# A change to a kernel

A Trainium2 kernel in Tile. Each change is traced through the code before it is run; then its result is given, and at the end why.

## The inputs

From the reference program:

~~~python
D_MODEL = 1024
BATCH = 1
SEQ = 256
DEPTH = 2
CONV_CH = 512
N_HEADS = 8
HEAD_DIM = 64
ATTN_CH = N_HEADS * HEAD_DIM
D_MIX = CONV_CH + ATTN_CH
D_IN = 2 * CONV_CH + 3 * ATTN_CH
CONV_K = 31
GRID_W = 64
WIN_R = 8
WIN_C = 16
Q_CB = 16
N_CB = GRID_W // Q_CB
BAND_C = Q_CB + WIN_C
D_FF = 2816
N_EXPERTS = 8
TOP_K = 2
D_FF_EXPERT = 3584
MOE_BLK = 128
N_DENSE = (DEPTH + 1) // 2
N_MOE = DEPTH // 2
D_PLE = 256
LN_EPS = 1e-5
DEEPNORM_ALPHA = (2.0 * DEPTH) ** 0.25
DEEPNORM_BETA = (8.0 * DEPTH) ** -0.25
CTX_LEN = 256
ATT_HEADS = 8
ATT_KV_HEADS = 2
ATT_HEAD_DIM = 64
ATT_WIDTH = ATT_HEADS * ATT_HEAD_DIM
KV_WIDTH = ATT_KV_HEADS * ATT_HEAD_DIM
WINDOW = 128
BLOCK = 128
ROPE_BASE = 10000.0
M_HEADS = 4
M_HEAD_DIM = 128
M_WIDTH = M_HEADS * M_HEAD_DIM
CONV_K_2 = 5
CHUNK = 128
N_DIR = 2
MIX_WIDTH = ATT_WIDTH + M_WIDTH
EPS = 1e-6
IN_COLS = 2 * ATT_WIDTH + 2 * KV_WIDTH + 5 * M_WIDTH + 2 * N_DIR * M_HEADS
_drawn_inputs = setup_inputs
def setup_inputs(seed=0):
    out = dict(first_inputs(seed))
    for name, value in second_inputs(seed + 1).items():
        if name != "x":
            out[name + "_2"] = value
    return out
def setup_inputs(seed=0):
    import zlib
    import numpy as np
    out = dict(_drawn_inputs(seed))
    spreads = {}
    factors = {'b_in': 4.811,
     'conv_b': 4.771,
     'conv_ln_g': 8.0,
     'conv_ln_b': 8.0,
     'rpb': 8.0,
     'ple_gate_b': 8.0,
     'b_ada_2': 5.401,
     'norm_g_2': 8.0,
     'conv_b_2': 176.654,
     'sink_2': 8.0,
     'head_g_2': 8.0,
     'final_g_2': 23.657}
    for name, (base, spread) in spreads.items():
        noise = np.random.default_rng([zlib.crc32(name.encode()), seed]).standard_normal(out[name].shape)
        drawn = base * np.exp(spread * noise) if base else spread * noise
        out[name] = __import__('jax').numpy.asarray(drawn.astype(out[name].dtype))
    for name, factor in factors.items():
        out[name] = (out[name] * factor).astype(out[name].dtype)
    return out
~~~

## The kernel

This version passes the check below. Parts that the changes do not touch are left out, as marked.

~~~python
import math
from contextlib import ExitStack, contextmanager
import numpy as np
import concourse.bass as bass
import concourse.tile as tile
from concourse import mybir
from concourse.bass import ds
F32 = mybir.dt.float32
F32R = mybir.dt.float32r
BF = mybir.dt.bfloat16
I32 = mybir.dt.int32
AF = mybir.ActivationFunctionType
ALU = mybir.AluOpType
AX = mybir.AxisListType.X
PSUM = bass.MemoryType.PSUM
P = 128
T = 256
D = 1024
DEPTH = 2
ALPHA = (2.0 * DEPTH) ** 0.25
NEG = -1e30
CAPS = [256, 128, 128, 128, 128, 64, 64, 64]
FF = 2816
FE = 3584
NE = 8
# ... lines 26 to 84 left out
        packs.append(np.concatenate(cols, axis=1))
# ... lines 86 to 100 left out
COL_AT = {}
def _columns(inp):
    parts, off = [], 0
    def add(name, v):
        nonlocal off
        parts.append(v)
        COL_AT[name] = off
        off += v.shape[1]
    def vec(name, v):
        add(name, np.ascontiguousarray(np.asarray(v).reshape(-1, P).T))
# ... lines 111 to 132 left out
class Kern:
    def __init__(self, ctx, tc, A, out, dump=None, upto=None):
        self.ctx, self.tc, self.nc, self.A, self.out = ctx, tc, tc.nc, A, out
        self.dump = dump or (lambda *a: None)
        self.upto = upto
        e = ctx.enter_context
        self.cst = e(tc.tile_pool(name="cst", bufs=1))
        self.sm = e(tc.tile_pool(name="sm", bufs=4))
        self.ps = e(tc.tile_pool(name="ps", bufs=1, space=PSUM))
    @contextmanager
    def phase(self, name, nraw, nhl, nx, nrow):
        self.nraw, self.nhl, self.nx, self.nrow = nraw, nhl, nx, nrow
        with self.tc.tile_pool(name="wp" + name, bufs=1) as self.wp, self.tc.tile_pool(name="big" + name, bufs=1) as self.big:
            yield
    def bank(self, tag, name):
        bufs = {"a": 4, "b": 2, "c": 2}[tag]
        return self.ps.tile([P, 512], F32, name=name, tag=tag, bufs=bufs)
    def small(self, shape, name, dt=F32):
        return self.sm.tile(shape, dt, name=name, tag=name)
    def C(self, name):
        which, o, n = CONST_AT[name]
        return (self.const2 if which else self.const)[:, o:o + n]
    def col(self, name, k, n=1):
        o = COL_AT[name] + k
        return self.cols[:, o:o + n]
    def wraw(self, src, k, n, rows=None):
        t = self.wp.tile([P, 2048], F32, name="wraw", tag="wraw", bufs=self.nraw)
        v = t[:, :k * n].rearrange("p (k n) -> p k n", n=n)
        self.nc.sync.dma_start(v, src)
        return v
    def wsplit(self, raw, k, n):
        nc = self.nc
        hi = self.wp.tile([P, 2048], F32R, name="whi", tag="whi", bufs=self.nhl)[:, :k * n].rearrange("p (k n) -> p k n", n=n)
        lo = self.wp.tile([P, 2048], F32R, name="wlo", tag="wlo", bufs=self.nhl)[:, :k * n].rearrange("p (k n) -> p k n", n=n)
        step = max(1, 1024 // n)
        for a in range(0, k, step):
            b = min(k, a + step)
            nc.scalar.activation(hi[:, a:b], raw[:, a:b], AF.Copy)
            nc.vector.tensor_sub(lo[:, a:b], raw[:, a:b], hi[:, a:b])
        return hi, lo
    def wload(self, w2d, k0, kn, c0, n):
        src = w2d[k0 * P:(k0 + kn) * P, c0:c0 + n].rearrange("(k p) n -> p k n", p=P)
        raw = self.wraw(src, kn, n)
        return self.wsplit(raw, kn, n)
    def mm3(self, ps, ahi, alo, bhi, blo, start, stop):
        mm = self.nc.tensor.matmul
        mm(ps, ahi, bhi, start=start, stop=False)
        mm(ps, ahi, blo, start=False, stop=False)
        mm(ps, alo, bhi, start=False, stop=stop)
    def split(self, hi, lo, src, hi_engine="act"):
        if hi_engine == "act":
            self.nc.scalar.activation(hi, src, AF.Copy)
        else:
            self.nc.vector.tensor_copy(hi, src)
        self.nc.vector.tensor_sub(lo, src, hi)
    def rsqrt(self, v, n, name, pool=None):
# ... lines 189 to 191 left out
        else:
            y, t = pool.tile([P, n], F32, name=name + "_y"), pool.tile([P, n], F32, name=name + "_t")
        nc.vector.tensor_scalar(t.bitcast(I32), v.bitcast(I32), 1, None, op0=ALU.logical_shift_right)
        nc.vector.tensor_scalar(y.bitcast(I32), t.bitcast(I32), -1.0, float(0x5F3759DF), op0=ALU.mult, op1=ALU.add)
        for _ in range(3):
# ... lines 197 to 200 left out
    def row(self, v, n=1024):
        t = self.big.tile([P, n], F32, name="row", tag=f"row{n}", bufs=self.nrow if n == 1024 else 1)
        self.nc.gpsimd.dma_start(t, bass.AP(tensor=v.tensor, offset=v.offset, ap=[[0, P], [1, n]]))
        return t
    def setup(self):
        nc, A = self.nc, self.A
        self.x_in = self.xp.tile([P, 2, D], F32, name="xin", tag="z", bufs=2)
        for t in range(2):
            nc.sync.dma_start(self.x_in[:, t], A["x"][0, t * P:(t + 1) * P])
        self.const = self.cst.tile(list(CONST.shape), F32, name="const")
        _, o, n = CONST_AT["ident"]
        nc.scalar.dma_start(self.const[:, o:o + n], A["consts"][:, o:o + n])
        self.cols = self.cst.tile(list(A["cols"].shape), F32, name="cols")
        nc.scalar.dma_start(self.cols, A["cols"])
        nc.scalar.dma_start(self.const[:, n:], A["consts"][:, n:])
        self.wr = self.cst.tile([P, 8, 8], F32, name="wr")
        nc.scalar.dma_start(self.wr, A["w_router"][0].rearrange("(k p) e -> p k e", p=P))
        self.ident = self.C("ident")
        self.ones = self.cst.tile([P, P], F32, name="ones")
        nc.vector.memset(self.ones, 1.0)
        self.om = self.cst.tile([P, P], F32, name="om")
        nc.vector.memset(self.om, 1.0 / 512)
        self.identb = self.cst.tile([P, P], BF, name="identb")
        nc.vector.tensor_copy(self.identb, self.ident)
        self.mb = self.cst.tile([P, 2, P], BF, name="mb")
        nc.vector.tensor_copy(self.mb[:, 0], self.C("m_le"))
        nc.vector.tensor_copy(self.mb[:, 1], self.C("m_ge"))
    def ln_hat(self, z, xhat):
        nc = self.nc
        st = self.small([P, 2, 6], "ln_st")
        for s in range(2):
            nc.vector.bn_stats(st[:, s], z[:, s * 512:(s + 1) * 512])
        mv = self.small([P, 2], "ln_mv")
        nc.vector.bn_aggr(mv, st)
        v = self.small([P, 1], "ln_v")
        nc.vector.tensor_scalar(v, mv[:, 1:2], 1e-5, None, op0=ALU.add)
        r = self.rsqrt(v, 1, "ln")
        nc.vector.tensor_scalar(xhat, z, mv[:, 0:1], r, op0=ALU.subtract, op1=ALU.mult)
    def to_T(self, xhat, gcol, bcol, keep=False):
        nc = self.nc
        hi = self.big.tile([P, 8, T], F32R, name="xhi", tag="xhi", bufs=self.nx)
        lo = self.big.tile([P, 8, T], F32R, name="xlo", tag="xlo", bufs=self.nx)
        full = self.keep_pool.tile([P, 8, T], F32, name="xfull") if keep else None
        for j in range(4):
# ... lines 245 to 249 left out
            f = full[:, 2 * j:2 * j + 2] if keep else self.big.tile([P, 2, T], F32, name="xTf", tag="xTf")
# ... lines 251 to 257 left out
    def affine_rows(self, h, g, b):
        nc = self.nc
        gr, br = self.row(g), self.row(b)
        for t in range(2):
            nc.vector.tensor_mul(h[:, t], h[:, t], gr)
            nc.vector.tensor_add(h[:, t], h[:, t], br)
    def wstat(self, ps, hi, lo, xhi, xlo, kk, k, start, stop, cols):
        mm = self.nc.tensor.matmul
        mm(ps, hi[:, kk, cols], xhi[:, k], start=start, stop=False)
        mm(ps, hi[:, kk, cols], xlo[:, k], start=False, stop=False)
        mm(ps, lo[:, kk, cols], xhi[:, k], start=False, stop=stop)
    def gemm_T(self, w2d, c0, n, xhi, xlo, evict, tag="a"):
        for p0 in range(0, n, 256):
            pn = min(256, n - p0)
            hi, lo = self.wload(w2d, 0, 8, c0 + p0, pn)
            pt = self.bank(tag, "gT")
            for bb in range(pn // P):
                ps = pt[:, bb * 256:(bb + 1) * 256]
                for k in range(8):
                    self.wstat(ps, hi, lo, xhi, xlo, k, k, k == 0, k == 7, slice(bb * P, (bb + 1) * P))
                evict(p0 // P + bb, ps)
    def gemm_tok(self, w2d, c0, n, xhi, xlo, evict, tag="a", K=8):
        pts = [self.bank(tag, "gk") for _ in range(2)]
        per = 2048 // n
# ... lines 282 to 292 left out
    def ln_T(self, z, g, b, gname, bname, keep=False, T_=True):
        for t in range(2):
            self.ln_hat(z[:, t], z[:, t])
        r = (None, None, None)
        if T_:
            r = self.to_T(z, lambda k: self.col(gname, k), lambda k: self.col(bname, k), keep)
        self.affine_rows(z, g, b)
        return r
    def first(self):
        nc, A, tc = self.nc, self.A, self.tc
        h = self.x_in
        hi, lo, _ = self.ln_T(h, A["ln_in_g"], A["ln_in_b"], "ln_in_g", "ln_in_b")
        self.dump("h0", h)
        for i in range(DEPTH):
            mhi, mlo = self.mixer(i, hi, lo)
            z = self.xp.tile([P, 2, D], F32, name="z1", tag="z", bufs=2)
# ... lines 309 to 311 left out
            for n in range(2):
                def ev(t, ps, n=n):
                    nc.vector.tensor_add(z[:, t, n * 512:(n + 1) * 512], ps, h[:, t, n * 512:(n + 1) * 512])
                self.gemm_tok(A["w_out"][i], n * 512, 512, mhi, mlo, ev)
            h = z
            with tc.tile_pool(name=f"route{i}", bufs=1) as self.keep_pool:
# ... lines 318 to 320 left out
            z = self.xp.tile([P, 2, D], F32, name="z2", tag="z", bufs=2)
# ... lines 322 to 332 left out
    def mixer(self, i, hi, lo):
        nc, A, tc = self.nc, self.A, self.tc
        w = A["w_in"][i]
        mhi = self.big.tile([P, 8, T], F32R, name="mhi", tag="xhi", bufs=2)
        mlo = self.big.tile([P, 8, T], F32R, name="mlo", tag="xlo", bufs=2)
        with tc.tile_pool(name=f"mix{i}", bufs=1) as mp:
            bias = mp.tile([P, 2, 8, 128], F32, name="bias")
# ... lines 340 to 343 left out
            sig = mp.tile([P, 4, T], F32, name="sig")
            u = mp.tile([P, 4, T + 30], F32, name="u", tag="u")
            nc.gpsimd.memset(u, 0.0)
            q = mp.tile([P, 4, T], F32, name="q")
            k = mp.tile([P, 4, T], F32, name="k")
            vb = mp.tile([P, 4, 512], F32, name="vb")
            vrow = mp.tile([P, 512], F32, name="vrow")
# ... lines 351 to 357 left out
            y = mp.tile([P, 4, T], F32, name="y")
# ... lines 359 to 370 left out
            v = mp.tile([P, 2, 512], F32, name="v", tag="sig")
# ... lines 372 to 382 left out
            sq = mp.tile([P, 4, T], F32, name="sq", tag="u")
# ... lines 384 to 387 left out
            var = mp.tile([P, T], F32, name="var")
# ... lines 389 to 396 left out
            for jp in range(2):
                s = mp.tile([P, 8, 128], F32, name="s", bufs=2)
# ... lines 399 to 414 left out
                nc.vector.tensor_reduce(mx, s, axis=AX, op=ALU.max, negate=True)
                sums = self.small([P, 8], "asum")
                for h in range(8):
                    nc.scalar.activation(s[:, h], s[:, h], AF.Exp, bias=mx[:, h:h + 1], accum_out=sums[:, h:h + 1])
                nc.vector.reciprocal(sums, sums)
                nc.vector.tensor_mul(s, s, sums[:, :, None].to_broadcast([P, 8, 128]))
                pT = mp.tile([P, 8, P], F32, name="pT")
# ... lines 422 to 433 left out
                for b in range(4):
                    src = po[:, b * P:(b + 1) * P].rearrange("p (j r c) -> p r j c", j=2, r=4)
                    dst = lambda tl: tl[:, 4 + b].rearrange("p (r j c) -> p r j c", r=4, j=4)[:, :, jp * 2:jp * 2 + 2]
                    nc.scalar.activation(dst(mhi), src, AF.Copy)
                    nc.vector.tensor_sub(dst(mlo), src, dst(mhi))
# ... lines 439 to 441 left out
    def ple(self, i, hi, lo, h, z):
        nc, A, tc = self.nc, self.A, self.tc
        with tc.tile_pool(name=f"ple{i}", bufs=1) as pp:
            pt_in = pp.tile([P, 2, 256], F32, name="p_in")
# ... lines 446 to 450 left out
            phi = pp.tile([P, 2, T], F32R, name="phi")
            plo = pp.tile([P, 2, T], F32R, name="plo")
            self.split(phi.rearrange("p k t -> p (k t)"), plo.rearrange("p k t -> p (k t)"), pt)
            e = pp.tile([P, 2, D], F32, name="e")
            gb = self.row(A["ple_gate_b"][i])
            for n in range(2):
                sl = slice(n * 512, (n + 1) * 512)
                def ev(t, ps):
                    nc.vector.tensor_add(e[:, t, sl], ps, gb[:, sl])
                    nc.scalar.activation(e[:, t, sl], e[:, t, sl], AF.Sigmoid)
                self.gemm_tok(A["ple_gate_w"][i], n * 512, 512, hi, lo, ev)
                def ev2(t, ps):
                    nc.vector.tensor_mul(e[:, t, sl], ps, e[:, t, sl])
                    nc.vector.scalar_tensor_tensor(z[:, t, sl], h[:, t, sl], ALPHA, e[:, t, sl],
                                                   op0=ALU.mult, op1=ALU.add)
                self.gemm_tok(A["ple_w"][i], n * 512, 512, phi, plo, ev2, K=2)
    def ffn_pass(self, pool, w1, w3, w2, hi, lo, nff, evict):
        nc = self.nc
        acc = [[self.bank("a", "acc") for _ in range(2)] for _ in range(2)]
        nchunk = nff // 256
        prev = None
        def down(c, ghi, glo, b0):
            whi, wlo = self.wsplit(self.wraw(w2(c * 2, 2), 2, 1024), 2, 1024)
            for kk in range(2):
                f = c * 2 + kk
                for t in range(2):
                    for n in range(2):
                        self.mm3(acc[t][n], ghi[:, b0 + kk, t * P:(t + 1) * P], glo[:, b0 + kk, t * P:(t + 1) * P],
                                 whi[:, kk, n * 512:(n + 1) * 512], wlo[:, kk, n * 512:(n + 1) * 512],
                                 start=(f == 0), stop=(f == nff // P - 1))
        for c in range(nchunk):
            ws = [self.wsplit(self.wraw(w(c * 256, 256), 8, 256), 8, 256) for w in (w1, w3)]
            if c % 2 == 0:
                ghi = pool.tile([P, 4, T], F32R, name="ghi", bufs=2)
                glo = pool.tile([P, 4, T], F32R, name="glo", bufs=2)
            for bb in range(2):
                b = c % 2 * 2 + bb
                pt = self.bank("b", "hps")
                for m in range(2):
                    for k in range(8):
                        wh, wl = ws[m]
                        self.wstat(pt[:, m * 256:(m + 1) * 256], wh, wl, hi, lo, k, k, k == 0, k == 7,
                                   slice(bb * P, (bb + 1) * P))
                s = pool.tile([P, T], F32, name="silu", bufs=2)
                nc.scalar.activation(s, pt[:, :256], AF.Silu)
                g = pool.tile([P, T], F32, name="gg", bufs=2)
                nc.vector.tensor_mul(g, s, pt[:, 256:])
                self.split(ghi[:, b], glo[:, b], g)
            if prev is not None:
                down(*prev)
            prev = (c, ghi, glo, c % 2 * 2)
        down(*prev)
        for t in range(2):
            for n in range(2):
                evict(t, n, acc[t][n])
    def ffn(self, hi, lo, z):
        nc, A = self.nc, self.A
        with self.tc.tile_pool(name="ffn", bufs=1) as pool:
            def up(w):
                return lambda c0, n: w[0][:, c0:c0 + n].rearrange("(k p) n -> p k n", p=P)
            def w2(f, kn):
                return A["ffn_w2"][0][f * P:(f + kn) * P].rearrange("(k p) n -> p k n", p=P)
            def ev(t, n, ps):
                sl = slice(n * 512, (n + 1) * 512)
                nc.vector.tensor_add(z[:, t, sl], z[:, t, sl], ps)
            self.ffn_pass(pool, up(A["ffn_w1"]), up(A["ffn_w3"]), w2, hi, lo, FF, ev)
    def router(self, full):
        nc = self.nc
        rt = self.keep_pool
        lg = rt.tile([P, 2, 8], F32, name="lg")
# ... lines 521 to 525 left out
        V = nc.vector
        lt8 = self.C("lt8").rearrange("p (a b) -> p a b", a=8)
        eid = self.C("eid")
        c1 = rt.tile([P, 2, 8, 8], F32, name="c1")
        c2 = rt.tile([P, 2, 8, 8], F32, name="c2")
        rank = rt.tile([P, 2, 8], F32, name="rank")
# ... lines 532 to 538 left out
        sel = rt.tile([P, 2, 8], F32, name="sel")
        V.tensor_scalar(sel, rank, 1.0, None, op0=ALU.is_le)
        pt = self.bank("c", "ppos")
        mm = nc.tensor.matmul
        before = self.C("before")
# ... lines 544 to 548 left out
        place = rt.tile([P, 2, 8], F32, name="place")
        V.scalar_tensor_tensor(place, pt[:, :16].rearrange("p (t e) -> p t e", t=2), 1.0, sel, op0=ALU.add, op1=ALU.mult)
        cnt = rt.tile([P, 8], F32, name="cnt")
        V.tensor_copy(cnt, pt[:, 16:24])
        d1 = rt.tile([P, 8, 8], F32, name="d1")
        d2 = rt.tile([P, 8, 8], F32, name="d2")
# ... lines 555 to 559 left out
        at = rt.tile([P, 8], F32, name="at")
        V.tensor_reduce(at, d1, axis=AX, op=ALU.add)
        oh = rt.tile([P, 8, 8], F32, name="oh")
        V.tensor_tensor(oh, at[:, None, :].to_broadcast([P, 8, 8]), eid[:, :, None].to_broadcast([P, 8, 8]), op=ALU.is_equal)
        V.tensor_mul(d1, oh, eid[:, None, :].to_broadcast([P, 8, 8]))
        ordf = rt.tile([P, 8], F32, name="ordf")
        V.tensor_reduce(ordf, d1, axis=AX, op=ALU.add)
        ordi = rt.tile([P, 8], I32, name="ordi")
# ... lines 568 to 570 left out
        cs = rt.tile([P, 8], F32, name="cs")
        V.tensor_reduce(cs, d2, axis=AX, op=ALU.add)
        V.tensor_sub(cs, cs, self.C("caps"))
        ovf = rt.tile([P, 1], F32, name="ovf")
        V.tensor_reduce(ovf, cs, axis=AX, op=ALU.max)
        V.tensor_scalar(ovf, ovf, 0.0, None, op0=ALU.max)
        self.ovi = self.cst.tile([P, 1], I32, name="ovi")
        V.tensor_copy(self.ovi, ovf)
        v1 = rt.tile([P, 2], F32, name="v1")
        V.tensor_reduce(v1, lg, axis=AX, op=ALU.max)
        m1 = rt.tile([P, 2, 8], F32, name="m1")
        m2 = rt.tile([P, 2, 8], F32, name="m2")
        V.tensor_scalar(m1, rank, 0.0, None, op0=ALU.is_equal)
        V.tensor_scalar(m2, rank, 1.0, None, op0=ALU.is_equal)
        lm = rt.tile([P, 2, 8], F32, name="lm")
        V.tensor_mul(lm, lg, m2)
        v2 = rt.tile([P, 2], F32, name="v2")
# ... lines 588 to 596 left out
        self.place = self.cst.tile([P, 2, 8], F32, name="places")
        self.gate = self.cst.tile([P, 2, 8], F32, name="gates")
# ... lines 599 to 606 left out
    def moe(self, _, h, z):
        nc, A, tc = self.nc, self.A, self.tc
        self.h, self.z = h, z
        with tc.tile_pool(name="moe", bufs=1) as mp:
            self.mp = mp
            for p in range(8):
                self.expert(p, 0, CAPS[p])
            ov = nc.values_load(self.ovi[0:1, 0:1], min_val=0, max_val=256)
            with tc.If(ov > 0):
                for p in (1, 2, 5, 6):
                    self.expert(p, CAPS[p], 128)
    def w_up(self, name, p, c0, n, k0=0, kn=8):
        w = self.A[name][0]
        return w[ds(self.ex[p], 1), k0 * P:(k0 + kn) * P, c0:c0 + n].rearrange("o (k p) n -> p (o k) n", p=P)
    def w_down(self, p, f, kn):
        return self.A["moe_w2"][0][ds(self.ex[p], 1), f * P:(f + kn) * P].rearrange("o (k p) n -> p (o k) n", p=P)
    def gather(self, p, s0, cap):
        nc, mp = self.nc, self.mp
        wide = max(cap, P)
        oh = mp.tile([P, 2, 256], F32, name="oh", bufs=2)[:, :, :wide]
        iota = self.C("iota2") if cap == 64 else self.C("iota")[:, s0:s0 + cap]
        for t in range(2):
            nc.vector.tensor_scalar(oh[:, t], iota, self.place[:, t, p:p + 1], None, op0=ALU.is_equal)
        if cap == 64:
            xs = mp.tile([P, 8, 64], F32, name="xs", bufs=2)
        else:
            xh = self.big.tile([P, 8, T], F32R, name="xeh", tag="xhi", bufs=2)[:, :, :cap]
            xl = self.big.tile([P, 8, T], F32R, name="xel", tag="xlo", bufs=2)[:, :, :cap]
        per = 512 // cap
        for j in range(8 // per):
            pt = self.bank("c", "pg")
            for jj in range(per):
                k = j * per + jj
                for t in range(2):
                    nc.tensor.matmul(pt[:, jj * cap:(jj + 1) * cap], self.h[:, t, k * P:(k + 1) * P], oh[:, t, :cap],
                                     start=(t == 0), stop=(t == 1))
            v = pt.rearrange("p (k s) -> p k s", s=cap)
            sl = slice(j * per, (j + 1) * per)
            if cap == 64:
                nc.scalar.activation(xs[:, sl], v, AF.Copy)
            else:
                nc.scalar.activation(xh[:, sl], v, AF.Copy)
                nc.vector.tensor_sub(xl[:, sl], v, xh[:, sl])
        ohT = mp.tile([P, 2, T], F32, name="ohT", bufs=2)
        gs = mp.tile([P, 2], F32, name="gs", bufs=2)
        pt = self.bank("c", "pgT")
        for s in range(wide // P):
            for t in range(2):
                nc.tensor.transpose(pt[:, s * 256 + t * P:s * 256 + (t + 1) * P], oh[:, t, s * P:(s + 1) * P], self.ident)
        nc.scalar.activation(ohT[:, :wide // P], pt[:, :wide * 2].rearrange("p (s t) -> p s t", t=T), AF.Copy)
        pt = self.bank("c", "pgs")
        for s in range(wide // P):
            for t in range(2):
                nc.tensor.matmul(pt[:, s:s + 1], oh[:, t, s * P:(s + 1) * P], self.gate[:, t, p:p + 1], start=(t == 0), stop=(t == 1))
        nc.vector.tensor_copy(gs[:, :wide // P], pt[:, :wide // P])
        return ((xs,) if cap == 64 else (xh, xl)), ohT, gs
    def add_z(self, t, n, ps):
        sl = slice(n * 512, (n + 1) * 512)
        self.nc.vector.tensor_add(self.z[:, t, sl], self.z[:, t, sl], ps)
    def expert(self, p, s0, cap):
        nc, mp = self.nc, self.mp
        x, ohT, gs = self.gather(p, s0, cap)
        mm = nc.tensor.matmul
        if cap == 256:
            yg = [mp.tile([P, D], F32, name="yg", tag="ygs", bufs=2) for _ in range(2)]
            def ev(s, n, ps):
                nc.scalar.activation(yg[s][:, n * 512:(n + 1) * 512], ps, AF.Copy, scale=gs[:, s:s + 1])
            self.ffn_pass(mp, lambda c0, n: self.w_up("moe_w1", p, c0, n), lambda c0, n: self.w_up("moe_w3", p, c0, n),
                          lambda f, kn: self.w_down(p, f, kn), x[0], x[1], FE, ev)
            for t in range(2):
                for n in range(2):
                    pt = self.bank("c", "pz")
                    for s in range(2):
                        mm(pt, ohT[:, s, t * P:(t + 1) * P], yg[s][:, n * 512:(n + 1) * 512], start=(s == 0), stop=(s == 1))
                    self.add_z(t, n, pt)
            return
        small = cap == 64
        ys = [self.bank("b", "y") for _ in range(1 if small else 2)]
        prev = None
        nchunk = FE // 512
        def down(c, g):
            pt = self.bank("c", "ptg")
            if small:
                for b in range(4):
                    nc.tensor.transpose(pt[:, b * 64:(b + 1) * 64], g[64:, b * P:(b + 1) * P], self.ident[64:, 64:])
                gT = mp.tile([P, 4, 64], F32, name="gT", bufs=2)
                nc.scalar.activation(gT, pt[:, :256].rearrange("p (b s) -> p b s", b=4), AF.Copy)
            else:
                for b in range(4):
                    nc.tensor.transpose(pt[:, b * P:(b + 1) * P], g[:, b * P:(b + 1) * P], self.ident)
                ghi = mp.tile([P, 4, P], F32R, name="eghi", tag="ghi", bufs=2)
                glo = mp.tile([P, 4, P], F32R, name="eglo", tag="glo", bufs=2)
                self.split(ghi.rearrange("p a b -> p (a b)"), glo.rearrange("p a b -> p (a b)"), pt)
            for k0 in (0, 2):
                raw = self.wraw(self.w_down(p, c * 4 + k0, 2), 2, 1024)
                if not small:
                    whi, wlo = self.wsplit(raw, 2, 1024)
                for kk in range(2):
                    f = c * 4 + k0 + kk
                    st, sp = f == 0, f == FE // P - 1
                    for n in range(2):
                        cs = slice(n * 512, (n + 1) * 512)
                        if small:
                            mm(ys[0][n * 64:(n + 1) * 64], gT[:, k0 + kk], raw[:, kk, cs], start=st, stop=sp)
                        else:
                            self.mm3(ys[n], ghi[:, k0 + kk], glo[:, k0 + kk], whi[:, kk, cs], wlo[:, kk, cs], st, sp)
        for c in range(nchunk):
            g = mp.tile([P, 512], F32, name="eg", bufs=2)
            s = mp.tile([P, 512], F32, name="es", bufs=2)
            if small:
                pt = self.bank("a", "h13")
                for kh in range(2):
                    ws = [self.wraw(self.w_up(w, p, c * 512, 512, kh * 4, 4), 4, 512) for w in ("moe_w1", "moe_w3")]
                    for kk in range(4):
                        k = kh * 4 + kk
# ... lines 722 to 725 left out
            else:
                hs = []
                for w in ("moe_w1", "moe_w3"):
                    pt = self.bank("a", "h")
                    hs.append(pt)
                    for kh in range(2):
                        raw = self.wraw(self.w_up(w, p, c * 512, 512, kh * 4, 4), 4, 512)
                        whi, wlo = self.wsplit(raw, 4, 512)
                        for kk in range(4):
                            k = kh * 4 + kk
                            self.mm3(pt, x[0][:, k], x[1][:, k], whi[:, kk], wlo[:, kk], k == 0, k == 7)
                nc.scalar.activation(s, hs[0], AF.Silu)
                nc.vector.tensor_mul(g, s, hs[1])
            if prev is not None:
                down(*prev)
            prev = (c, g)
        down(*prev)
        yg = mp.tile([P, 2, 512], F32, name="ygs", tag="ygs", bufs=2)
        if small:
            nc.scalar.activation(yg[:, 0], ys[0], AF.Copy, scale=gs[:, 0:1])
        else:
            for n in range(2):
                nc.scalar.activation(yg[:, n], ys[n], AF.Copy, scale=gs[:, 0:1])
        for t in range(2):
            for n in range(2):
                pt = self.bank("c", "pz")
                if small:
                    mm(pt, ohT[n * 64:(n + 1) * 64, 0, t * P:(t + 1) * P], yg[n * 64:(n + 1) * 64, 0], start=True, stop=True)
                else:
                    mm(pt, ohT[:, 0, t * P:(t + 1) * P], yg[:, n], start=True, stop=True)
                self.add_z(t, n, pt)
    def second_setup(self):
        nc, A = self.nc, self.A
        self.const2 = self.c2.tile(list(CONST2.shape), F32, name="const2")
        nc.scalar.dma_start(self.const2, A["consts2"])
        self.mp_ = self.c2.tile([P, 2, P], BF, name="mpos")
        nc.vector.tensor_scalar(self.mp_, self.mb, -1.0, None, op0=ALU.mult)
        self.sinkr = self.c2.tile([P, 2, 8], F32, name="sinkr")
        v = A["sink_2"]
        nc.scalar.dma_start(self.sinkr, bass.AP(tensor=v.tensor, offset=v.offset, ap=[[0, P], [8, 2], [1, 8]]))
    def ada(self, l):
        nc, A = self.nc, self.A
        if l == 0:
            self.scp = self.c2.tile([P, 8, 32], F32, name="scp")
# ... lines 770 to 773 left out
        mods = self.c2.tile([P, 2, 24], F32, name=f"mods{l}")
        for ch in range(6):
# ... lines 776 to 782 left out
            row = self.big.tile([P, 512], F32, name="adarow", tag="adarow")
# ... lines 784 to 793 left out
    def rms_hat(self, x, out):
        nc = self.nc
        ss = self.small([P, 2], "rss")
        for t in range(2):
            nc.scalar.activation(out[:, t], x[:, t], AF.Square, accum_out=ss[:, t:t + 1])
        nc.vector.tensor_scalar(ss, ss, 1.0 / D, 1e-6, op0=ALU.mult, op1=ALU.add)
        r = self.rsqrt(ss, 2, "rms")
        for t in range(2):
            nc.vector.tensor_scalar(out[:, t], x[:, t], r[:, t:t + 1], None, op0=ALU.mult)
    def att_weights(self, l, c0, half):
# ... lines 804 to 806 left out
        t = self.wp.tile([P, 2048], F32, name="wraw", tag="wraw", bufs=self.nraw)
# ... lines 808 to 810 left out
        hi = self.wp.tile([P, 2048], F32R, name="whi", tag="whi", bufs=self.nhl)
        lo = self.wp.tile([P, 2048], F32R, name="wlo", tag="wlo", bufs=self.nhl)
# ... lines 813 to 816 left out
        return hi.rearrange("p (k n) -> p k n", k=8), lo.rearrange("p (k n) -> p k n", k=8)
    def gemm_att(self, l, c0, xhi, xlo, evict):
        for half in range(2):
            hi, lo = self.att_weights(l, c0, half)
            pt = self.bank("a", "gA")
            for g2 in range(2):
                ps = pt[:, g2 * 256:(g2 + 1) * 256]
                for k in range(8):
                    self.wstat(ps, hi, lo, xhi, xlo, k, k, k == 0, k == 7, slice(g2 * P, (g2 + 1) * P))
                evict(half * 2 + g2, ps)
    def hybrid(self, l, s, xt, pool, full):
        nc, A, V, S = self.nc, self.A, self.nc.vector, self.nc.scalar
        w = A["w_in_2"][l]
        mods = self.mods[l]
        xh = self.big.tile([P, 2 * D], F32, name="xh2", tag="z", bufs=2).rearrange("p (t d) -> p t d", t=2)
        self.rms_hat(xt, xh)
        hi, lo, _ = self.to_T(xh, lambda k: mods[:, s, 8 + k:9 + k], lambda k: mods[:, s, k:k + 1])
        nm = "xc"[s]
        wgr = pool.tile([P, 8, 16], F32, name="wgr")
        nc.gpsimd.dma_start(wgr, w[:, 3840:3856].rearrange("(k p) n -> p k n", p=P))
        wg = [self.wp.tile([P, 2048], F32R, name=n, tag=n, bufs=self.nhl)[:, :1024].rearrange("p (k n) -> p k n", k=8)
# ... lines 838 to 849 left out
        ir = pool.tile([36, T], F32, name="ir")
        fr = pool.tile([36, T], F32, name="fr")
# ... lines 852 to 854 left out
        qk = pool.tile([P, 8, T], F32, name="qk")
        def ev_qk(b, ps):
            up = pool.tile([P, T + 4], F32, name="up", bufs=2)
            nc.gpsimd.memset(up[:, 0:2], 0.0)
            nc.gpsimd.memset(up[:, T + 2:], 0.0)
            S.activation(up[:, 2:2 + T], ps, AF.Copy)
            cw = lambda j: self.col(f"conv_w_2{l}", b * 5 + j)
            V.tensor_scalar(qk[:, b], up[:, 0:T], cw(0), None, op0=ALU.mult)
            for j in range(1, 5):
                V.scalar_tensor_tensor(qk[:, b], up[:, j:j + T], cw(j), qk[:, b], op0=ALU.mult, op1=ALU.add)
            S.activation(qk[:, b], qk[:, b], AF.Silu, bias=self.col(f"conv_b_2{l}", b))
        self.gemm_T(w, 1280, 1024, hi, lo, ev_qk)
        ve = pool.tile([P, 2, 4, 129], F32, name="ve")
# ... lines 868 to 870 left out
        kT = self.keys[l, s] = self.c2.tile([P, T], F32, name=f"kT{l}{s}") if s else pool.tile([P, T], F32, name="kT")
        vt = self.vals[l, s] = self.c2.tile([P, 2, P], F32, name=f"vt{l}{s}") if s else pool.tile([P, 2, P], F32, name="vt")
        vT = pool.tile([P, T], F32, name="vT")
        def rope(dst, src, cos, sin):
            pr = self.bank("c", "prope")
            nc.tensor.matmul(pr[:, :T], self.C("perm"), src, start=True, stop=True)
            t2 = pool.tile([P, T], F32, name="rt2")
            V.tensor_mul(t2, pr[:, :T], self.C(sin))
            V.tensor_mul(dst, src, self.C(cos))
            V.tensor_add(dst, dst, t2)
        def ev_kv(b, ps):
# ... lines 882 to 889 left out
            else:
                kr = pool.tile([P, T], F32, name="qraw", bufs=2)
# ... lines 892 to 894 left out
        if full:
            qT = pool.tile([P, 4, T], F32, name="qT")
            def ev_q(g, ps):
                if s:
                    V.tensor_scalar(qT[:, g], ps, 0.125, None, op0=ALU.mult)
                else:
                    qr = pool.tile([P, T], F32, name="qraw", bufs=2)
                    S.activation(qr, ps, AF.Copy)
                    rope(qT[:, g], qr, "cosq", "sinq")
            self.gemm_att(l, 0, hi, lo, ev_q)
            az = pool.tile([P, 4, T], F32, name="az")
            self.gemm_att(l, 768, hi, lo, lambda g, ps: S.activation(az[:, g], ps, AF.Silu))
            so = pool.tile([P, 2, 512], F32, name="so")
            self.gemm_tok(w, 2816, 512, hi, lo, lambda t, ps: S.activation(so[:, t], ps, AF.Sigmoid))
            sz = pool.tile([P, 2, 512], F32, name="sz")
            hgr = self.row(A["head_g_2"][l], 512)
            def ev_z(t, ps):
                S.activation(sz[:, t], ps, AF.Silu)
                V.tensor_mul(sz[:, t], sz[:, t], hgr)
# ... lines 914 to 917 left out
        mhi = self.big.tile([P, 8, T], F32R, name="mhi2", tag="xhi", bufs=self.nx)
        mlo = self.big.tile([P, 8, T], F32R, name="mlo2", tag="xlo", bufs=self.nx)
# ... lines 920 to 926 left out
        gr = self.big.tile([P, D], F32, name="gater", tag="row1024", bufs=self.nrow)
        for hh in range(2):
            pgb = self.bank("c", "pgb")
            for kk in range(4):
                k = hh * 4 + kk
                dg = self.sm.tile([P, P], F32, name="dg", bufs=2)
# ... lines 933 to 936 left out
        for n in range(2):
            pts = [self.bank("a", "po2") for _ in range(2)]
            for part in (1, 0):
                t_ = self.wp.tile([P, 2048], F32, name="wraw", tag="wraw", bufs=self.nraw)
# ... lines 941 to 955 left out
            for t in range(2):
                sl = slice(n * 512, (n + 1) * 512)
                tmp = pool.tile([P, 512], F32, name="otmp", tag="p512", bufs=3)
# ... lines 959 to 961 left out
    def gate_rows(self, pool, ir, fr, l, s):
        nc, V, S = self.nc, self.nc.vector, self.nc.scalar
        rw = lambda n: pool.tile([36, T], F32, name="r_" + n)
# ... lines 965 to 968 left out
        mc = pool.tile([36, 3], F32, name="r_mc")
        dl = pool.tile([36, 2], F32, name="r_dl")
# ... lines 971 to 978 left out
        def vw(t, d, c):
            r = slice(32 * d, 32 * d + 4)
            v = t[r, c * P:(c + 1) * P]
            return v[:, ::-1] if d else v
# ... lines 983 to 998 left out
        if s == 1:
            mf = self.mfin[l] = self.c2.tile([36, 1], F32, name=f"mfin{l}")
# ... lines 1001 to 1011 left out
        cols = pool.tile([P, 8, 36], F32, name="gcols")
        V.tensor_copy(cols, pc[:, :288].rearrange("p (q n) -> p q n", q=8))
        kd = 0 if s == 0 else 1
        dg = pool.tile([36, 36], F32, name="dg36")
# ... lines 1016 to 1018 left out
        dec = pool.tile([P, 36], F32, name="dec")
        V.tensor_copy(dec, pd[:, :36])
        return M, cols, dec
    def mlstm(self, pool, qk, ve, st, l, s, full):
# ... lines 1023 to 1027 left out
        if s:
            Ct = self.Ct[l] = self.c2.tile([P, 8, 129], F32, name=f"Ct{l}")
# ... lines 1030 to 1032 left out
        hs = pool.tile([P, 2, 4, P], F32, name="hs") if full else None
        ST, kt = {}, {}
        for c in range(2):
# ... lines 1036 to 1043 left out
            kt[c] = pool.tile([P, 4, P], F32, name="kt", bufs=2)
            S.activation(kt[c], pk.rearrange("p (h d) -> p h d", h=4), AF.Copy, scale=ks)
        for k in range(2):
            for d in range(2):
# ... lines 1048 to 1050 left out
                if full:
# ... lines 1052 to 1055 left out
                    AT = pool.tile([P, 512], F32, name="AT", tag="p512", bufs=3).rearrange("p (h t) -> p h t", h=4)
# ... lines 1057 to 1059 left out
                    for hp in range(2):
# ... lines 1061 to 1064 left out
                        if inter:
# ... lines 1066 to 1069 left out
                            ie = pool.tile([P, 2, 129], F32, name="ie", bufs=2)
# ... lines 1071 to 1088 left out
                for hp in range(2):
                    pc = self.bank("c", "pC")
                    for j in range(2):
                        h = hp * 2 + j
                        kw = pool.tile([P, P], F32, name="kw", bufs=2)
# ... lines 1094 to 1103 left out
    def mpost(self, pool, hs, so, sz, mhi, mlo):
        nc, V, S = self.nc, self.nc.vector, self.nc.scalar
        hm = hs.rearrange("p c h d -> p c (h d)")
        jk = pool.tile([P, P], F32, name="jk")
        ss = pool.tile([P, 8], F32, name="mss")
# ... lines 1109 to 1123 left out
    def attend(self, pool, l, qT, srcs, window, az, mhi, mlo):
# ... lines 1125 to 1127 left out
        W = nk * 256
        for n in range(2):
            qs = slice(n * P, (n + 1) * P)
            po = self.bank("b", "po3")
            for gh in range(2):
                pT = self.big.tile([P, 2 * D], F32, name="pT2", tag="z", bufs=2)[:, :4 * W].rearrange(
                    "p (k v g q) -> p k v g q", k=2 * nk, v=2, g=2)
                for g2 in range(2):
                    for kv in range(2):
# ... lines 1137 to 1149 left out
                        p = pool.tile([P, 512], F32, name="prob", tag="p512", bufs=3)[:, :W]
# ... lines 1151 to 1168 left out
            at = pool.tile([P, 512], F32, name="att", tag="p512", bufs=3).rearrange("p (g q) -> p g q", g=4)
            V.tensor_mul(at, po.rearrange("p (g q) -> p g q", g=4), az[:, :, qs])
            self.split(mhi[:, :4, qs], mlo[:, :4, qs], at)
    def second(self, x):
        nc, A, tc, V = self.nc, self.A, self.tc, self.nc.vector
# ... lines 1174 to 1178 left out
        ctx = self.xp.tile([P, 2, D], F32, name="ctxt", tag="z", bufs=2)
        for t in range(2):
            nc.scalar.dma_start(ctx[:, t], A["ctx_2"][0, t * P:(t + 1) * P])
        for l in range(2):
            with tc.tile_pool(name=f"ctx{l}", bufs=1) as pool:
# ... lines 1184 to 1186 left out
        for l in range(2):
            with tc.tile_pool(name=f"lat{l}", bufs=1) as pool:
                self.hybrid(l, 0, x, pool, True)
            self.dump(f"x{l}", x)
        xo = self.big.tile([P, 2 * D], F32, name="xo", tag="z", bufs=2).rearrange("p (t d) -> p t d", t=2)
# ... lines 1192 to 1196 left out
def build(ctx, tc, A, out, dump=None, upto=None):
    K = Kern(ctx, tc, A, out, dump, upto)
    K.xp = ctx.enter_context(tc.tile_pool(name="xp", bufs=1))
    K.setup()
    with K.phase("1", 4, 3, 2, 2):
        h = K.first()
    if upto:
        return K
    with tc.tile_pool(name="c2", bufs=1) as K.c2, K.phase("2", 3, 2, 1, 1):
        K.second(h)
    return K
def build_second(ctx, tc, A, out, dump=None, upto=None):
    K = Kern(ctx, tc, A, out, dump, upto)
    K.xp = ctx.enter_context(tc.tile_pool(name="xp", bufs=1))
    K.setup()
    x = K.xp.tile([P, 2, D], F32, name="xs", tag="z", bufs=2)
    for t in range(2):
        tc.nc.scalar.dma_start(x[:, t], A["xin"][t * P:(t + 1) * P])
    with tc.tile_pool(name="c2", bufs=1) as K.c2, K.phase("2", 3, 2, 1, 1):
        K.second(x)
    return K
_DIRECT = ["x", "p", "ln_in_g", "ln_in_b", "w_in", "b_in", "w_out", "b_out", "ln1_g", "ln1_b", "ffn_w1", "ffn_w3", "ffn_w2",
           "w_router", "moe_w1", "moe_w3", "moe_w2", "ple_w", "ple_gate_w", "ple_gate_b", "ln2_g", "ln2_b", "ctx_2",
           "w_ada_2", "w_in_2", "sink_2", "head_g_2", "w_out_2", "final_g_2"]
def _layout(inputs):
    arrays = {n: np.ascontiguousarray(inputs[n]) for n in _DIRECT}
    dr, dc = _rpb_index()
    g = np.asarray(inputs["rpb"])[:, :, dr, dc]
    arrays["rpbg"] = np.ascontiguousarray(g.transpose(0, 2, 3, 1, 4, 5).reshape(DEPTH, P, 2, 8, P))
    arrays["cols"] = _columns(inputs)
    arrays["consts"] = CONST
    arrays["consts2"] = CONST2
    return arrays
def kernel(**inputs):
# ... lines 1231 to 1233 left out
    arrays, A = {}, {}
    for name, a in _layout(inputs).items():
        arrays[f"in_{name}"] = a
        A[name] = nc.dram_tensor(f"in_{name}", a.shape, mybir.dt.from_np(a.dtype), kind="ExternalInput").ap()
    out = nc.dram_tensor("out_0", (1, T, D), F32, kind="ExternalOutput").ap()
# ... lines 1239 to 1243 left out
~~~

## The check

Each version is built for the chip and then run in the instruction-level simulator with its race detector on. The run must end, and the outputs must be finite and agree with the reference within bounds. A version can fail by a data race, a semaphore race, a deadlock, NaN or inf, wrong values, a read of memory that it has not written, or a refusal by the build. The simulator fills memory that was never written with NaN and refuses most reads of bytes that still belong to an earlier tile. Tile gives a tile its slot at its first write; tiles of one tag take their slots in the order in which the code first writes them, while other ready work may be reordered; a deadlock over slots is found when the kernel is built.

## Change 1, to the kernel above

~~~diff
--- before.py
+++ after.py
@@ -469,22 +469,20 @@
         acc = [[self.bank("a", "acc") for _ in range(2)] for _ in range(2)]
         nchunk = nff // 256
         prev = None
-        def down(c, ghi, glo, b0):
+        def down(c, ghi, glo):
             whi, wlo = self.wsplit(self.wraw(w2(c * 2, 2), 2, 1024), 2, 1024)
             for kk in range(2):
                 f = c * 2 + kk
                 for t in range(2):
                     for n in range(2):
-                        self.mm3(acc[t][n], ghi[:, b0 + kk, t * P:(t + 1) * P], glo[:, b0 + kk, t * P:(t + 1) * P],
+                        self.mm3(acc[t][n], ghi[:, kk, t * P:(t + 1) * P], glo[:, kk, t * P:(t + 1) * P],
                                  whi[:, kk, n * 512:(n + 1) * 512], wlo[:, kk, n * 512:(n + 1) * 512],
                                  start=(f == 0), stop=(f == nff // P - 1))
         for c in range(nchunk):
             ws = [self.wsplit(self.wraw(w(c * 256, 256), 8, 256), 8, 256) for w in (w1, w3)]
-            if c % 2 == 0:
-                ghi = pool.tile([P, 4, T], F32R, name="ghi", bufs=2)
-                glo = pool.tile([P, 4, T], F32R, name="glo", bufs=2)
+            ghi = pool.tile([P, 2, T], F32R, name="ghi", bufs=2)
+            glo = pool.tile([P, 2, T], F32R, name="glo", bufs=2)
             for bb in range(2):
-                b = c % 2 * 2 + bb
                 pt = self.bank("b", "hps")
                 for m in range(2):
                     for k in range(8):
@@ -495,10 +493,11 @@
                 nc.scalar.activation(s, pt[:, :256], AF.Silu)
                 g = pool.tile([P, T], F32, name="gg", bufs=2)
                 nc.vector.tensor_mul(g, s, pt[:, 256:])
-                self.split(ghi[:, b], glo[:, b], g)
+                self.split(ghi[:, bb], glo[:, bb], g)
             if prev is not None:
                 down(*prev)
-            prev = (c, ghi, glo, c % 2 * 2)
+            prev = (c, ghi, glo)
+            yield
         down(*prev)
         for t in range(2):
             for n in range(2):
@@ -513,7 +512,8 @@
             def ev(t, n, ps):
                 sl = slice(n * 512, (n + 1) * 512)
                 nc.vector.tensor_add(z[:, t, sl], z[:, t, sl], ps)
-            self.ffn_pass(pool, up(A["ffn_w1"]), up(A["ffn_w3"]), w2, hi, lo, FF, ev)
+            for _ in self.ffn_pass(pool, up(A["ffn_w1"]), up(A["ffn_w3"]), w2, hi, lo, FF, ev):
+                pass
     def router(self, full):
         nc = self.nc
         rt = self.keep_pool
@@ -609,12 +609,40 @@
         self.h, self.z = h, z
         with tc.tile_pool(name="moe", bufs=1) as mp:
             self.mp = mp
-            for p in range(8):
-                self.expert(p, 0, CAPS[p])
+            self.moe_main()
             ov = nc.values_load(self.ovi[0:1, 0:1], min_val=0, max_val=256)
             with tc.If(ov > 0):
                 for p in (1, 2, 5, 6):
-                    self.expert(p, CAPS[p], 128)
+                    for _ in self.expert(p, CAPS[p], 128, self.gather(p, CAPS[p], 128)):
+                        pass
+    def moe_main(self):
+        big = self.expert(0, 0, CAPS[0], self.gather(0, 0, CAPS[0]))
+        small = [p for p in range(8) if CAPS[p] == 64]
+        mid = [p for p in range(8) if CAPS[p] == 128]
+        ready = {p: self.gather(p, 0, 64) for p in small[:2]}
+        n = 0
+        def smalls():
+            for i, p in enumerate(small):
+                for c, _ in enumerate(self.expert(p, 0, 64, ready.pop(p))):
+                    if c == 3 and i + 2 < len(small):
+                        ready[small[i + 2]] = self.gather(small[i + 2], 0, 64)
+                    yield
+        side = smalls()
+        steps_b, steps_s = FE // 256 + 1, (FE // 512 + 1) * len(small)
+        done = 0
+        for i in range(steps_b):
+            next(big, None)
+            while done < (i + 1) * steps_s // steps_b:
+                next(side, None)
+                done += 1
+        for g in (big, side):
+            for _ in g:
+                pass
+        ready = {mid[0]: self.gather(mid[0], 0, 128)}
+        for i, p in enumerate(mid):
+            for c, _ in enumerate(self.expert(p, 0, 128, ready.pop(p))):
+                if c == 4 and i + 1 < len(mid):
+                    ready[mid[i + 1]] = self.gather(mid[i + 1], 0, 128)
     def w_up(self, name, p, c0, n, k0=0, kn=8):
         w = self.A[name][0]
         return w[ds(self.ex[p], 1), k0 * P:(k0 + kn) * P, c0:c0 + n].rearrange("o (k p) n -> p (o k) n", p=P)
@@ -647,8 +675,8 @@
             else:
                 nc.scalar.activation(xh[:, sl], v, AF.Copy)
                 nc.vector.tensor_sub(xl[:, sl], v, xh[:, sl])
-        ohT = mp.tile([P, 2, T], F32, name="ohT", bufs=2)
-        gs = mp.tile([P, 2], F32, name="gs", bufs=2)
+        ohT = mp.tile([P, 2, T], F32, name="ohT", bufs=3)
+        gs = mp.tile([P, 2], F32, name="gs", bufs=4)
         pt = self.bank("c", "pgT")
         for s in range(wide // P):
             for t in range(2):
@@ -663,16 +691,16 @@
     def add_z(self, t, n, ps):
         sl = slice(n * 512, (n + 1) * 512)
         self.nc.vector.tensor_add(self.z[:, t, sl], self.z[:, t, sl], ps)
-    def expert(self, p, s0, cap):
+    def expert(self, p, s0, cap, ready):
         nc, mp = self.nc, self.mp
-        x, ohT, gs = self.gather(p, s0, cap)
+        x, ohT, gs = ready
         mm = nc.tensor.matmul
         if cap == 256:
             yg = [mp.tile([P, D], F32, name="yg", tag="ygs", bufs=2) for _ in range(2)]
             def ev(s, n, ps):
                 nc.scalar.activation(yg[s][:, n * 512:(n + 1) * 512], ps, AF.Copy, scale=gs[:, s:s + 1])
-            self.ffn_pass(mp, lambda c0, n: self.w_up("moe_w1", p, c0, n), lambda c0, n: self.w_up("moe_w3", p, c0, n),
-                          lambda f, kn: self.w_down(p, f, kn), x[0], x[1], FE, ev)
+            yield from self.ffn_pass(mp, lambda c0, n: self.w_up("moe_w1", p, c0, n), lambda c0, n: self.w_up("moe_w3", p, c0, n),
+                                     lambda f, kn: self.w_down(p, f, kn), x[0], x[1], FE, ev)
             for t in range(2):
                 for n in range(2):
                     pt = self.bank("c", "pz")
@@ -714,7 +742,7 @@
             g = mp.tile([P, 512], F32, name="eg", bufs=2)
             s = mp.tile([P, 512], F32, name="es", bufs=2)
             if small:
-                pt = self.bank("a", "h13")
+                pt = self.bank("c", "h13")
                 for kh in range(2):
                     ws = [self.wraw(self.w_up(w, p, c * 512, 512, kh * 4, 4), 4, 512) for w in ("moe_w1", "moe_w3")]
                     for kk in range(4):
@@ -739,6 +767,7 @@
             if prev is not None:
                 down(*prev)
             prev = (c, g)
+            yield
         down(*prev)
         yg = mp.tile([P, 2, 512], F32, name="ygs", tag="ygs", bufs=2)
         if small:
~~~

### Trace

1. The hunks in order.
- `ffn_pass`: `down` loses `b0`; `ghi`/`glo` shrink from `[P, 4, T]` to `[P, 2, T]` and are made every chunk (tags ghi, glo, 2 slots each). A `yield` is added per chunk.
- `ffn`: drains the generator.
- `moe`: calls `moe_main`; the overflow loop drains `expert(...)` with an explicit gather.
- `moe_main`: new; interleaves expert 0 with experts 5, 6, 7, then runs 1 to 4, gathering ahead.
- `gather`: `ohT` has 3 slots instead of 2, `gs` 4 instead of 2. `xs` and `oh` stay at 2.
- `expert`: takes `ready`, becomes a generator with `yield from` and `yield`; `h13` moves from PSUM tag a (4 banks) to tag c (2 banks).

2. `ghi` indices. Chunk c writes `ghi[:, bb]` for bb 0, 1 and `down` reads `ghi[:, kk]` for kk 0, 1 with `f = c * 2 + kk`. Trip c=0 covers f 0, 1; c=6 covers 12, 13; the last for FE, c=13, covers 26, 27, and `nff // P - 1` is 27. For FF, nchunk is 11 and the last f is 21, equal to 22 - 1. Chunk c+1's tile is written before `down` of c, so two tiles are alive, and two slots exist. Chunk 2's tile takes chunk 0's slot, whose reader `down(0)` was written in trip 1. The indices agree.

3. Is `gather` run in time, given that `expert` is now lazy? In `self.expert(0, 0, CAPS[0], self.gather(0, 0, CAPS[0]))` the argument is evaluated at the call, so the gather instructions for expert 0 precede everything. `ready` then gathers 5 and 6. With CAPS `[256,128,128,128,128,64,64,64]`, `small` is [5, 6, 7] and `mid` is [1, 2, 3, 4]. All eight experts run once, and `ready.pop(p)` finds its key each time: 7 is put in at c=3 of expert 5. The dictionary logic closes.

4. Interleave counts. `steps_b` is 3584/256 + 1 = 15; `steps_s` is (7 + 1) * 3 = 24. The `done` target is 1, 3, 4, 6 for i = 0, 1, 2, 3. The fourth `next(side)` obtains c=3 of expert 5 and runs `self.gather(7, 0, 64)`, at i=2. At that moment expert 0 has written three chunks of fourteen. The draining loops afterwards finish any remainder.

5. Banks of tag a and b. Expert 0's four `acc` tiles hold all four a banks from `down(0)` to the evict. The moved `h13` no longer asks for a, so a has no other user until the mids. Tag b has two banks: `ys` of a small expert holds one from its first `down` to its `yg` copy, leaving one for `hps`. Each `hps` is released by the `AF.Silu` activation and the multiply, and slots come from a free pool, so the single remaining bank can be reused while `ys` stays. `ys` needs no `hps` result. Tag b closes.

6. Tag xhi in the mids. The gather of mid i+1 at c=4 takes the second `xeh` slot while mid i holds the first; mid i-1 is finished by then. `ohT` has at most two live there, and `pg` can be evacuated. No suspicion remains there.

7. What is held when `gather(7)` is written? `xs` has 2 slots: expert 5's tile and expert 6's tile. Expert 6 has not begun. Expert 5 has been through c=0..3, and `h13` for c=4, 5, 6 is still to be written; the four lines inside that loop are left out (722 to 725). The small branch takes its gathered rows from `x`, which is `(xs,)`, and `h13` has no other printed writer; no other printed line consumes `xs`, so its readers are there.
`ohT` has 3 slots: experts 0, 5 and 6. Each is read only by the final `pz` matmuls of its expert, such as `mm(pt, ohT[n * 64:(n + 1) * 64, 0, ...`. `gs` has 4 slots, so 7 gets the fourth.

8. Question: can gather(7) wait harmlessly for a free `xs` and `ohT` while expert 5 goes on? Its first PSUM tile is `pt = self.bank("c", "pg")`. With cap 64, `per` is 8 and j takes one trip, so one bank of c receives sixteen matmuls. These need only `self.h` and `oh`; `oh` has 2 slots and its earlier tiles' readers are done. The evacuation is `nc.scalar.activation(xs[:, sl], v, AF.Copy)`, the first write of the third `xs`. It needs the slot of expert 5 or expert 6. So `pg` keeps one c bank.

9. Next in tag order is `pgT`. Its transposes take the other c bank. The evacuation is the activation into `ohT[:, :wide // P]`, the first write of the fourth `ohT`; three slots are held. So `pgT` keeps the second c bank. Next comes `pgs`, which needs a third c bank, and tag c has two (`"c": 2`).

10. Who can free either? `xs` of 5 is freed after `h13` of c=6. `h13` of c=4 is now `self.bank("c", "h13")`, first written after `pg`, `pgT` and `pgs` in code order, so it cannot take a bank before them. `xs` of 6 is freed still later, after more `h13` tiles of tag c. `ohT` of 5, 6 and 0 is freed after a `pz`, each `self.bank("c", "pz")`, also behind in tag c. Expert 0's remaining chunks need no c bank themselves, but its `ohT` readers do, so letting expert 0 run ahead frees nothing.

11. Could reordering escape? Other ready work may move, but tiles of one tag are first written in code order. The c tiles written before gather(7), `h13` of c=0..3 and `ptg` of 0..2 among them, can all drain. After that the next three are `pg`, `pgT`, `pgs`, whatever the schedule. The cycle is: `pgs` waits for `pg` or `pgT`; `pg` waits for `xs`; `pgT` waits for `ohT`; both wait for tiles that follow `pgs` in tag c. Raising `ohT` from 2 to 3 covers 0, 5 and 6 but not 7.

12. Does either shortage alone lock? With only `ohT` short, `pg` would drain, and `pgs` and later tiles could share one bank. With only `xs` short, `pgT` would drain in the same way. Here both are short at once, so both banks are caught.

13. Remaining places, briefly. SBUF: `ghi` and `glo` drop from 4 KiB to 2 KiB per slot, saving 8 KiB per partition, while `ohT` adds 2 KiB. The overflow branch gathers and drains one expert at a time, as before. The operands of the moved `h13` stay in PSUM and are written by matmuls, which the Trainium skill names as TensorE's output path.

14. Weighing: the index changes and the a and b banks hold together. The gather of expert 7 during expert 5 leaves both c banks waiting on slots that only later c tiles can release, on every schedule. The forecast is a slot deadlock, found while the kernel is built.

Verdict before the run: it deadlocks (chance of passing: 4 in 100).

### Result

The version deadlocked.

~~~text
DeadlockException: Deadlock detected!
Tile ctxt_16670 (needed by I-16671, InstDMACopy from kernel.py::1210) is waiting for a slot of tag 'z' of pool 'xp' (bufs=2); all of that tag's slots are held by z1_4256, z2_4661.
Tile oh_8998 (needed by I-8999, InstTensorScalarPtr from kernel.py::657) is waiting for a slot of tag 'oh' (without tag= or offset=, a tile's tag is its name) of pool 'moe' (bufs=2); all of that tag's slots are held by oh_5610, oh_8333.
Tile xs_5613 (needed by I-5631, InstActivation from kernel.py::674) is waiting for a slot of tag 'xs' (without tag= or offset=, a tile's tag is its name) of pool 'moe' (bufs=2); all of that tag's slots are held by xs_4921, xs_4953.
Tile pgs_5638 (needed by I-5639, InstMatmult from kernel.py::688) is waiting for a slot of tag 'c' of pool 'ps' (bufs=2); all of that tag's slots are held by pgT_5634, pg_5614.
Tile ohT_5632 (needed by I-5637, InstActivation from kernel.py::684) is waiting for a slot of tag 'ohT' (without tag= or offset=, a tile's tag is its name) of pool 'moe' (bufs=3); all of that tag's slots are held by ohT_4904, ohT_4940, ohT_4972.
Tile wraw_5838 (needed by I-5839, InstDMACopy from kernel.py::161) is waiting for a slot of tag 'wraw' (without tag= or offset=, a tile's tag is its name) of pool 'wp1' (bufs=4); all of that tag's slots are held by wraw_5805, wraw_5807, wraw_5817, wraw_5819.
If the tiles on a line above must be live at the same time, raise bufs= for their tag or give some of them another tag.
  line 1268, in kernel: with tile.TileContext(nc) as tc, ExitStack() as ctx:
~~~

## Trying a fix

Steps 7 to 11 found it: gather(7), written inside expert 5, makes xs_5613 and ohT_5632, while xs_4921 and xs_4953 (5, 6) and ohT_4904, ohT_4940, ohT_4972 (0, 5, 6) hold every slot; pg_5614 and pgT_5634 then keep both c banks from pgs_5638.

~~~diff
--- before.py
+++ after.py
@@ -620,11 +620,11 @@
         small = [p for p in range(8) if CAPS[p] == 64]
         mid = [p for p in range(8) if CAPS[p] == 128]
-        ready = {p: self.gather(p, 0, 64) for p in small[:2]}
+        ready = {p: self.gather(p, 0, 64) for p in small[:1]}
         n = 0
         def smalls():
             for i, p in enumerate(small):
                 for c, _ in enumerate(self.expert(p, 0, 64, ready.pop(p))):
-                    if c == 3 and i + 2 < len(small):
-                        ready[small[i + 2]] = self.gather(small[i + 2], 0, 64)
+                    if c == 3 and i + 1 < len(small):
+                        ready[small[i + 1]] = self.gather(small[i + 1], 0, 64)
                     yield
         side = smalls()
~~~

Gathering one expert ahead leaves at most two live xs (5 and 6, then 6 and 7) and three live ohT, expert 0 included. Every pg, pgT and pgs can then drain before the next h13. No tile or slot is added, so space does not grow. The key for 6 or 7 is present before its pop. The remaining risk is a second fault hidden in the interleaving or in the left-out h13 lines; the printed tags all close in code order. Chance of passing: 91 in 100.

The patched version passed the check.

The pass confirms that gathering one small expert ahead removes the slot cycle and that no second fault stops this check; the patched version was not run on a chip. It cures the fault and keeps the interleaving with expert 0. What it gives up is part of the lookahead: expert 6 is now gathered during expert 5, and expert 7 during expert 6. Three `xs` and four `ohT` slots would be another place to mend, untested here.

## Why change 1 failed

The deciding rule comes from the check's statement: tiles of one tag are first written in code order. The matmuls that would free the held `xs` and `ohT` slots write tiles that come behind the waiting one in tag `c`, so no reordering helps. Before the change, `expert` called `gather` itself, one expert after another, and `h13` was in tag `a`. The `z`, `oh` and `wraw` lines of the message are likely consequences.

On a chip. The build stops while the instructions are being ordered, so no program exists and nothing reaches a chip.

The trace in hindsight. Steps 7 to 11 hold and decide the case. Step 4's targets put the early gather in the fourth `next(side)`, at i=2, as a recount confirms.

Step 7 infers the readers of `xs` from left-out lines; the held `xs` slots in the message fit that. Step 12's claim that either shortage alone would drain was not run. Step 13 is wrong to speak of the operands of `h13` as lying in PSUM: what lies there is the `h13` tile itself, which `self.bank` makes. As to the space reasoning of step 13, the patched version keeps the same tiles and slot counts and passed, which bears out that they fit.

To carry over. When a change prefetches through tags that share a small PSUM pool, list at each prefetch every live holder of each evacuation target. Then check whether the work that would free those holders writes tiles that come later in the same PSUM tag, and whether the tiles waiting for evacuation take all of that tag's slots.
